# A change to a kernel

A Trainium2 kernel in raw Bass. Each change is traced through the code before it is run; then its result is given, and at the end why.

## The inputs

From the reference program:

~~~python
D_MODEL = 1024
BATCH = 1
SEQ = 512
DEPTH = 1
N_META = 16
BLOCK = 128
PAD = BLOCK - N_META
CHUNK = 64
HG_HEADS = D_MODEL // 128
HG_DK = 128
HG_DV = 128
HG_KDIM = HG_HEADS * HG_DK
HG_WIDTH = HG_HEADS * HG_DV
DA_HEADS = D_MODEL // 128
DA_D = 64
DA_WIDTH = DA_HEADS * 2 * DA_D
ROPE_DIM = DA_D // 4
ROPE_THETA = 500000.0
EPS = 1e-6
PROJ_SIZES = (HG_KDIM, HG_KDIM, HG_WIDTH, HG_WIDTH,
              DA_WIDTH, DA_WIDTH, DA_WIDTH, DA_WIDTH, D_MODEL, D_MODEL)
PROJ_WIDTH = sum(PROJ_SIZES)
kernel_name = "hgrn2_diffattn_gated_hybrid"
_drawn_inputs = setup_inputs
def setup_inputs(seed: int = 0) -> dict:
    key = jax.random.key(seed)
    ks = jax.random.split(key, 14)
    f32 = jnp.float32
    nrm = lambda k, shape, s: jax.random.normal(k, shape, f32) * s
    return {
        "x": nrm(ks[0], (BATCH, SEQ, D_MODEL), 1.0),
        "meta_tokens": nrm(ks[1], (N_META, D_MODEL), 1.0),
        "norm_g": 1.0 + nrm(ks[2], (DEPTH, D_MODEL), 0.02),
        "w_in": nrm(ks[3], (DEPTH, D_MODEL, PROJ_WIDTH), D_MODEL ** -0.5),
        "hg_lb_logits": nrm(ks[4], (DEPTH + 1, HG_KDIM), 0.5),
        "hg_norm_g": 1.0 + nrm(ks[5], (DEPTH, HG_DV), 0.02),
        "da_lambda": nrm(ks[6], (DEPTH, 4, DA_D), 0.1),
        "da_norm_g": 1.0 + nrm(ks[7], (DEPTH, 2 * DA_D), 0.02),
        "w_branch_a": nrm(ks[8], (DEPTH, HG_WIDTH, D_MODEL), HG_WIDTH ** -0.5),
        "w_branch_b": nrm(ks[9], (DEPTH, DA_WIDTH, D_MODEL), DA_WIDTH ** -0.5),
        "w_out": nrm(ks[10], (DEPTH, D_MODEL, D_MODEL), D_MODEL ** -0.5),
        "final_g": 1.0 + nrm(ks[11], (D_MODEL,), 0.02),
    }
def setup_inputs(seed=0):
    import zlib
    import numpy as np
    out = dict(_drawn_inputs(seed))
    spreads = {}
    factors = {'norm_g': 3.44, 'hg_norm_g': 8.0, 'da_norm_g': 8.0, 'final_g': 2.827}
    for name, (base, spread) in spreads.items():
        noise = np.random.default_rng([zlib.crc32(name.encode()), seed]).standard_normal(out[name].shape)
        drawn = base * np.exp(spread * noise) if base else spread * noise
        out[name] = __import__('jax').numpy.asarray(drawn.astype(out[name].dtype))
    for name, factor in factors.items():
        out[name] = (out[name] * factor).astype(out[name].dtype)
    return out
~~~

## The kernel

This version passes the check below. Parts that the changes do not touch are left out, as marked.

~~~python
from dataclasses import dataclass
import numpy as np
import concourse.bass as bass
from concourse import mybir
F32 = mybir.dt.float32
F32R = mybir.dt.float32r
BF16 = mybir.dt.bfloat16
U8 = mybir.dt.uint8
ALU = mybir.AluOpType
ACT = mybir.ActivationFunctionType
AX = mybir.AxisListType
P = 128
D = 1024
SEQ = 512
META = 16
TOK = META + SEQ
KT = D // P
HEADS = D // P
CH = SEQ // P
NT = CH + 1
EPS = 1e-6
LAM_INIT = 0.2
DA_D = 64
SCALE = DA_D ** -0.5
ROPE_DIM = DA_D // 4
ROPE_THETA = 500000.0
NEG = -1e30
# ... lines 28 to 34 stand in the diff
SLOTS = 7
UNIT_SLOTS = 4
SLOT_OF = (0, 2, 3, 1)
SETS = 2
UNITS = 4
PARTS = 7
PAIRS = ((HI, HZ), (AV, AZ), (HF, HQ), (AK, AQ))
PAIRS_A_HEAD = len(PAIRS)
PART_ORDER = (0, 1, 4, 5, 3, 6, 2)
T_ORDER = (1, 5, 2, 4)
BY_VECTOR = (0, 1, 5, 6)
BY_DMA = (3, 2, 4)
FIRST = 2 * UNITS
UNITS_END = FIRST + 2 * UNITS
GATES = KT - 2
HEAD_PAIRS = PAIRS_A_HEAD * HEADS - 2
ALL_PAIRS = HEAD_PAIRS + GATES
B0 = UNITS_END + PARTS * ALL_PAIRS + 1
OPENED = 2 * UNITS
LOWS_OPENED = UNITS + 1
ORDER = [(d, 0) for d in range(4)] + [(d, 1) for d in range(4)] + [(d, j) for d in range(4, KT) for j in range(2)]
BRANCH_UNITS = len(ORDER)
ALL_UNITS = BRANCH_UNITS + 8
Y_BANKS = ((1, 0, 2, 3), (4, 5, 6, 7))
OUT_BANKS = ((1, 4, 0, 5), (2, 6, 3, 7))
SLOTS_FIRST = 8 * UNITS + 4 * PARTS - 2
SLOTS_A_HEAD = 2 * PARTS * PAIRS_A_HEAD
HG_STEPS = ["l1", "l2", "l4", "l8", "l16", "l32", "l64", "keys", "values", "sums", "out", "turn"]
AT_STEPS = ["s0", "s1", "values", "t0", "s2", "a0", "t1", "a1", "t2", "s3", "a2", "t3", "a3", "turn"]
HG, AT = len(HG_STEPS), len(AT_STEPS)
FIRST_HG_AT = dict(zip(HG_STEPS, (2, 6, 10, 14, 17, 20, 23, 27, 29, 31, 35, 51)))
FIRST_AT_AT = dict(zip(AT_STEPS, (16, 16, 28, 31, 32, 34, 34, 36, 37, 40, 43, 48, 50, 57)))
HG_AT = dict(zip(HG_STEPS, (2, 7, 11, 14, 18, 22, 25, 28, 30, 33, 35, 52)))
AT_AT = dict(zip(AT_STEPS, (27, 27, 28, 33, 33, 35, 35, 37, 37, 39, 42, 46, 48, 55)))
@dataclass(frozen=True)
class Pair:
    q: object
    set: int
    loads: object
    gate: int = 0
    fours: object = 0
    adds: object = 0
def pair_of(h, p):
    q, loads = PAIRS_A_HEAD * h - 2 + p, 2 * h + 2 + p // 2
    if p % PAIRS_A_HEAD == PAIRS_A_HEAD - 1:
        return Pair(q, p % 2, loads, 0, h + 1 + p // PAIRS_A_HEAD)
    return Pair(q, p % 2, loads, 0, 0, (PAIRS_A_HEAD - 1) * h + p - 1)
def gate_pair(n):
    return Pair(HEAD_PAIRS + n, n % 2, 2 * HEADS + 2 + n // 2, n, HEADS + n + 1)
def constants():
    ident = np.eye(P, dtype=np.float32)
    q, k = np.arange(P)[:, None], np.arange(P)[None, :]
    bias = np.zeros((P, SEQ), np.float32)
    bias[:, SEQ - P:] = np.where(k <= q, np.float32(0), np.float32(NEG))
# ... lines 89 to 104 left out
    return {"c_ident": ident, "c_bias": bias, "c_masks": masks, "c_rope": rope}
def build(nc, x, meta_tokens, norm_g, w_in, lb_logits, hg_norm_g, da_lambda, da_norm_g,
# ... lines 107 to 141 left out
    ident, o = at("ident", [P, P], F32, o)
# ... lines 143 to 173 left out
    rows_in, o2 = at("rows_in", [2 * HEADS + 2, P], F32, o2)
# ... lines 175 to 189 left out
    lbt = cols(2 * HEADS + 2)
    f_mul, f_neg, f_add, e_0, e_1, e_m = (cols(HEADS) for _ in range(6))
# ... lines 192 to 195 left out
    ps = nc.alloc_psum_tensor("ps", [P, 8, 512], F32)
    def bank(i):
        return ps[:, i, :]
# ... lines 199 to 203 left out
    ident_in, norm_in, meta_in, rows_ready, tables_in = (sem(n) for n in (
        "ident_in", "norm_in", "meta_in", "rows_ready", "tables_in"))
# ... lines 206 to 210 left out
    hi_ready, lo_ready, w_used = sem("hi_ready"), sem("lo_ready"), sem("w_used")
# ... lines 212 to 229 left out
    v_pre, a_pre, g_pre, pe_pre = sem("v_pre"), sem("a_pre"), sem("g_pre"), sem("pe_pre")
    x_half = sem("x_half")
    u_ready_hi, u_ready_lo = sem("u_ready_hi"), sem("u_ready_lo")
    x_squared, x_ms, x_rstd, x_normed, x_turned = (sem(n) for n in (
        "x_squared", "x_ms", "x_rstd", "x_normed", "x_turned"))
# ... lines 235 to 249 left out
    def used(pr, j):
        return UNITS_END + PARTS * pr.q + PART_ORDER.index(j) + 1 + (PARTS if j == 4 else 0)
    def blk(a, i):
        return a[:, i // 2, i % 2 * BLK:(i % 2 + 1) * BLK]
    def part_at(a, j):
        return blk(a, PART_ORDER.index(j))
# ... lines 256 to 274 left out
    def unit_hi(act, r, loads, slot, free, negate=False):
        act.wait_ge(w_loaded[r], 16 * loads)
        if free is not None:
            act.wait_ge(w_used, free)
        act.activation(w_hi[:, slot, :], raw_at(r), ACT.Copy).then_inc(hi_ready, 1)
        if negate:
            act.activation(w_lo[:, slot, :], raw_at(r), ACT.Copy, scale=-1.0).then_inc(unit_neg, 1)
    def unit_lo(eng, n, r, slot, ready):
        eng.wait_ge(hi_ready, n)
        eng.tensor_tensor(w_lo[:, slot, :], raw_at(r), w_hi[:, slot, :].bitcast(F32), ALU.subtract).then_inc(ready, 1)
    def part_hi(act, pr, *js):
        for j in js:
            if j == 5:
                act.wait_ge(sum2_made, pr.q + 1)
            elif j == 6:
                act.wait_ge(sum4_made, pr.q + 1)
            elif j == 1:
                act.wait_ge(s1_added[pr.set], sets_done(pr))
            elif j == 2:
                act.wait_ge(s3_added[pr.set], sets_done(pr))
            elif j == 4:
# ... lines 296 to 327 left out
    def hg(h, step):
        return HG * (h + 1) + HG_STEPS.index(step) + 1
    def atn(h, step):
        return AT * (h + 1) + AT_STEPS.index(step) + 1
# ... lines 332 to 342 left out
    with block:
        @block.sync
        def _(sp):
# ... lines 346 to 379 left out
            for i in range(CH):
# ... lines 381 to 383 left out
                elif i == 1:
                    columns(0, HF, 0)
            columns(0, HQ, 1)
            sp.dma_start(rows_in[0:2 * HEADS, :], lb_logits.rearrange("r (h p) -> (r h) p", p=P)) \
                .then_inc(rows_ready, 16)
            sp.dma_start(rows_in[2 * HEADS:2 * HEADS + 1, :], hg_norm_g).then_inc(rows_ready, 16)
            sp.dma_start(rows_in[2 * HEADS + 1:2 * HEADS + 2, :], da_norm_g).then_inc(rows_ready, 16)
# ... lines 391 to 398 left out
            sp.wait_ge(lo_ready, 1)
            columns(0, HI, 0)
            sp.wait_ge(lo_ready, 2)
            columns(0, HZ, 1)
            sp.wait_ge(lo_ready, 3)
            columns(0, AV, 2)
            sp.wait_ge(lo_ready, 4)
            columns(0, AZ, 3)
            sp.wait_ge(lo_ready, LOWS_OPENED)
# ... lines 408 to 414 left out
            with sp.Fori(0, HEADS - 2) as i:
                loads_of_head(i + 1, False)
            loads_of_head(HEADS - 1, True)
            for n in range(GATES):
                before = gate_pair(n - 2) if n >= 2 else pair_of(HEADS - 1, n + 2)
# ... lines 420 to 422 left out
            for u, (d, j) in enumerate(ORDER):
# ... lines 424 to 429 left out
                else:
                    sp.wait_ge(lo_ready, LOWS_OPENED + u - 3)
                load(u % 4, (w_branch_a, w_branch_b)[j][d:d + 1, :, :])
            for half in range(2):
                for c in range(4):
                    u = BRANCH_UNITS + 4 * half + c
                    sp.wait_ge(lo_ready, LOWS_OPENED + u - 3)
# ... lines 437 to 446 left out
        def _(pool):
# ... lines 448 to 451 left out
            for n, i in enumerate(X_ORDER):
# ... lines 453 to 482 left out
                for pr, after, ahead in ((p_0, p_1_, p_2), (p_1_, p_2, p_3)):
                    add_part(pr, 4)
                    add_part(after, 3)
                    add_s3(ahead)
                    add_part(after, 2)
                    add_s1(ahead)
                second_half_of(h)
            def second_half_of(h):
                p_2, p_3, p_4, p_5 = (pair_of(h, 2), pair_of(h, 3), pair_of(h + 1, 0), pair_of(h + 1, 1))
                add_part(p_2, 4)
                rstd_pow(2 * h + 1)
                add_s3(p_4)
                add_part(p_3, 3)
                add_s1(p_4)
                add_part(p_3, 2)
                rstd_pow(2 * h + 2)
                add_part(p_4, 3)
                add_s3(p_5)
                add_part(p_4, 2)
                add_s1(p_5)
            add_unit(0, 1, 1)
            add_unit(1, 2, 2)
            add_unit(2, 3, 3)
            p_2, p_3 = pair_of(0, 2), pair_of(0, 3)
            add_s3(p_2)
            add_s1(p_2)
            add_part(p_2, 3)
            add_s3(p_3)
            add_part(p_2, 2)
            add_s1(p_3)
            second_half_of(0)
            with pool.Fori(0, HEADS - 1) as i:
                head(i + 1)
            for n in range(2, GATES):
                add_s3(gate_pair(n))
                add_s1(gate_pair(n))
            for j in BY_DMA:
                pool.wait_ge(part_added[j], 16 * (3 * HEADS - 2 if j == 4 else HEAD_PAIRS + 1))
            for r in range(SETS):
                pool.wait_ge(s3_added[r], sets_done(gate_pair(GATES - SETS + r)))
                pool.wait_ge(s1_added[r], sets_done(gate_pair(GATES - SETS + r)))
            pool.drain()
            for t in range(CH):
                pool.wait_ge(o_ms, t + 1)
                pool.tensor_tensor(rstd[:, t:t + 1], ms[:, t:t + 1], half_neg[:, 0:1], ALU.pow).then_inc(o_rstd, 1)
        @block.tensor
        def _(pe):
            def three(dst, w, rhs, start, stop):
                pe.matmul(dst, w[0], rhs[0], start=start, stop=False, skip_group_check=True)
                pe.matmul(dst, w[0], rhs[1], start=False, stop=False, skip_group_check=True)
                return pe.matmul(dst, w[1], rhs[0], start=False, stop=stop, skip_group_check=True)
            def turn_x(n):
                i = X_ORDER[n]
                if n == 0:
# ... lines 537 to 546 stand in the diff
                                         ident[0:META, 0:META])
                    else:
                        if (n, k) == (0, KT // 2):
                            pe.wait_ge(x_normed, 1)
                        t = pe.transpose(bank(4 + 2 * (i % 2) + k // 4)[:, (k % 4) * P:(k % 4 + 1) * P],
                                         x_in[:, i, k * P:(k + 1) * P], ident[:, :])
                t.then_inc(x_turned, 1)
            def recurrent_out(s, b):
                if s == 1:
                    t = bank(2)[:, b * HALF:(b + 1) * HALF]
                else:
                    t = ps[:, b, b * META:META + HALF]
                return t.rearrange("p (c t) -> p c t", t=P) if b else t
            def recurrent_in(s, b, k):
                if b:
                    return tuple(backwards(a, k) for a in (uT_hi, uT_lo))
                return tuple(a[:, k, META if s == 1 else 0:META + HALF] for a in (uT_hi, uT_lo))
            def section(s, slot, ks):
                for k in ks:
                    w = tuple(a[:, slot, k * P:(k + 1) * P] for a in (w_hi, w_lo))
                    if s in (0, 1, 4):
                        for b in range(2):
                            last = three(recurrent_out(s, b), w, recurrent_in(s, b, k), k == 0 and (s, b) != (1, 1),
                                         k == KT - 1)
                    elif s % 2 == 0:
                        for b in range(2):
                            rhs = tuple(a[:, k, b * (TOK // 2):(b + 1) * (TOK // 2)] for a in (uT_hi, uT_lo))
                            last = three(PAIR[:, b, :], w, rhs, k == 0, k == KT - 1)
                    else:
                        rhs = tuple(a[:, k, META:TOK] for a in (uT_hi, uT_lo))
                        last = three(bank(2), w, rhs, k == 0, k == KT - 1)
                    if k % 4 == 3:
                        last.then_inc(w_used, 1)
            def unit(j, k):
                if k == 0:
                    if j == 0:
                        pe.wait_ge(lo_ready, LOWS_OPENED)
                        pe.wait_ge(sec_taken, UNITS - 1)
                    else:
                        pe.wait_ge(unit_added[j - 1], 16)
                    if j == 1:
                        pe.wait_ge(sec_taken, UNITS)
                    elif j == 2:
                        pe.wait_ge(sec_taken, UNITS + 1)
                    elif j == 3:
                        pe.wait_ge(gate_ready, 3)
                section(4 + j, j, [k])
            def part(pr, j, half, meta):
                from_ = 0 if meta else META
                if half == 0:
                    pe.wait_ge(*low_done(pr, j))
                    if j == 0 and not (isinstance(pr.q, int) and pr.q == 0):
                        pe.wait_ge(c11_taken, pr.q)
                    elif j == 1 and not (isinstance(pr.q, int) and pr.q == 0):
                        pe.wait_ge(c12_out, pr.q)
                    elif j == 5:
                        pe.wait_ge(seeded, pr.q + 1)
                    elif j == 2:
                        pe.wait_ge(p50_saved, pr.q + 1)
                    elif j == 6:
                        pe.wait_ge(p1_saved, pr.q + 1)
                    elif j == 4:
                        pe.wait_ge(c22_out, pr.q + 1)
                for k in (2 * half, 2 * half + 1):
                    if j in (0, 3):
                        dst = bank(0)[:, from_:META + HALF]
                        rhs = tuple(a[:, (0 if j == 0 else KT // 2) + k, from_:META + HALF] for a in (uT_hi, uT_lo))
                    elif j == 6:
                        dst = bank(2)[:, 0:HALF]
                        rhs = tuple(a[:, KT // 2 + k, META + HALF:TOK] for a in (uT_hi, uT_lo))
                    else:
                        dst = bank(2)[:, 0:HALF] if j == 1 else chain_of(pr)
                        rhs = tuple(a[:, T_ORDER.index(j), k, :] for a in (t_hi, t_lo))
                    w = tuple(part_at(a, j)[:, k * P:(k + 1) * P] for a in (w_hi, w_lo))
                    last = three(dst, w, rhs, j in (0, 1) and k == 0, k == KT // 2 - 1)
                if half == 1:
                    last.then_inc(w_used, skipped(pr, j) + 1)
            def skipped(pr, j):
                if isinstance(pr.q, int) and (pr.q, j) == (0, 1):
                    return 1
                return 0
            def first_pairs(step):
                steps = [(pair_of(0, 2), j) for j in PART_ORDER if j != 4]
                steps += [(pair_of(0, 2) if j == 4 else pair_of(0, 3), j) for j in PART_ORDER]
                pr, j = steps[step // 2]
                if step == 0:
                    pe.wait_ge(sec_taken, UNITS + 2)
                elif step == 2:
                    pe.wait_ge(gate_ready, 4)
                if pr.q == 0 and step % 2 == 0 and j in T_ORDER:
                    pe.wait_ge(t_ready, T_ORDER.index(j) + 1)
                part(pr, j, step % 2, True)
            def half_section(s, half):
                pe.wait_ge(lo_ready, s + 1)
                pe.wait_ge(u_ready_lo, (3, NT)[half])
                for k in range(KT):
                    last = three(recurrent_out(s, half), tuple(a[:, s + 3 & 3, k * P:(k + 1) * P] for a in (w_hi, w_lo)),
                                 recurrent_in(s, half, k), k == 0, k == KT - 1)
                    if half == 1 and k % 4 == 3:
                        last.then_inc(w_used, 1)
# ... lines 647 to 658 stand in the diff
            half_section(1, 1)
            for s in range(2, UNITS):
                pe.wait_ge(lo_ready, s + 1)
                pe.wait_ge(sec_taken, s - 1)
                section(s, s + 3 & 3, range(KT))
            def level(h, e):
                dst = bank(level_bank(e))
                if e == 1:
                    pe.wait_ge(k_ready, h + 1)
                    pe.wait_ge(og_ready, 2 * h + 1)
                    for c in range(CH):
                        mm = pe.matmul(ps[:, B_S + c // 2, (c % 2) * 192:(c % 2 + 1) * 192],
                                       kk[:, META + c * P:META + (c + 1) * P], q_1[:, c, :], start=True, stop=True)
                    mm.then_inc(hg_done, 1)
                    return
                pe.wait_ge(lvl_ready, 7 * h + e - 1)
                if e > 3:
                    pe.wait_ge(lvl_taken, 7 * h + e - 2)
                elif e == 3:
                    pe.wait_ge(og_ready, 2 * h + 2)
                if e == 7:
                    if isinstance(h, int) and h == 0:
                        pe.wait_ge(sec_taken, UNITS + 1)
                    else:
                        pe.wait_ge(c11_taken, pair_of(h, 0).q + 1)
                    pe.transpose(dst[0:META, 256:256 + P], vT_a[:, 0:META], ident[:, :])
                m = LEVELS[e - 1]
                for i in range(CH // 2):
                    mm = pe.matmul(walk(dst, i * P // 2, (P, 2), (m, P // (2 * m)), (1, m)),
                                   k_mix[:, i, :],
                                   walk(qq[:, i * P:], m, (HALF - m, 2), (2 * m, P // (2 * m)), (1, m)),
                                   start=True, stop=True)
                mm.then_inc(hg_done, 1)
            def keys_token_major(h):
                pe.wait_ge(lvl_ready, 7 * h + 7)
                pe.wait_ge(lvl_taken, 7 * h + 7)
                for c in range(CH - 1):
                    pe.transpose(bank(B_A)[:, c * P:(c + 1) * P],
                                 kk[:, META + c * P:META + (c + 1) * P], ident[:, :])
                pe.transpose(bank(B_A)[0:META, (CH - 1) * P:], kk[:, 0:META], ident[:, :]).then_inc(hg_done, 1)
            def values_token_major(vT, b, done):
                for c in range(CH):
                    mm = pe.transpose(bank(b)[:, c * P:(c + 1) * P],
                                      vT[:, META + c * P:META + (c + 1) * P], ident[:, :])
                mm.then_inc(done, 1)
            def state_sums(h):
                pe.wait_ge(va_ready, h + 1)
                g = bank(B_A)
                for c in range(CH - 1):
                    pe.matmul(g[:, (c + 1) * P:(c + 2) * P], k_tok[:, c, :], v_a[:, c, :], start=True, stop=True)
                pe.matmul(g[:, 0:P], k_tok[:, CH - 1, :], v_a[:, CH, :], start=True, stop=True) \
                    .then_inc(hg_done, 1)
            def outputs(h):
                pe.wait_ge(st_ready, h + 1)
                if not (isinstance(h, int) and h == 0):
                    pe.wait_ge(c21_taken, pair_of(h, 1).q + 1)
# ... lines 715 to 719 left out
            def turn(h, branch, b, done):
# ... lines 721 to 723 left out
                for c in range(CH):
                    dst = bank(b)[:, c * P:(c + 1) * P]
                    mm = pe.transpose(dst[:, ::-1] if branch == 0 and c >= CH // 2 else dst, on[:, c, :], ident[:, :])
                mm.then_inc(done, 1)
            def scores(h, b):
# ... lines 729 to 731 left out
                elif b > 1:
# ... lines 733 to 754 left out
            def turn_probs(h, b):
                pe.wait_ge(p_ready, 4 * h + b + 1)
                p = e1[:, b % 2, :]
                if b == 0:
                    pe.wait_ge(vb_ready, h + 1)
                    pe.transpose(bank(B_T)[0:META, 256:256 + P], vT_b[:, 0:META], ident[:, :])
                else:
                    pe.wait_ge(pT_ready, 4 * h + b)
                for j in range(b + 1):
                    pe.transpose(bank(B_T)[:, j * P:(j + 1) * P], p[:, META + j * P:META + (j + 1) * P],
                                 ident[:, :])
                dst = bank(B_T if b < CH - 1 else B_A)[0:META, 3 * P:]
                pe.transpose(dst, p[:, 0:META], ident[:, :]).then_inc(at_done, 1)
# ... lines 768 to 832 left out
            with pe.Fori(0, HEADS - 2) as i:
                head(i + 1, False)
            head(HEADS - 1, True)
            for n in range(GATES):
                if n == 0:
                    pe.wait_ge(og_ready, 2 * HEADS + 1)
                    pe.wait_ge(nb_ready, 4 * HEADS)
                for j in PART_ORDER:
                    for half in range(2):
                        if j != 4:
                            part(gate_pair(n), j, half, False)
                        elif n > 0:
                            part(gate_pair(n - 1), j, half, False)
                        else:
                            part(pair_of(HEADS - 1, PAIRS_A_HEAD - 1), j, half, False)
            branches = (oa_hi, oa_lo), (ob_hi, ob_lo)
            pe.wait_ge(oalo_ready, 4)
            for u, (d, j) in enumerate(ORDER):
                if u == 0:
                    pe.wait_ge(c21_taken, ALL_PAIRS - 1)
                elif u == 1:
                    pe.wait_ge(c11_taken, ALL_PAIRS)
                elif u == 2:
                    pe.wait_ge(c12_out, ALL_PAIRS)
                elif u == 3:
                    pe.wait_ge(c21_taken, ALL_PAIRS)
                elif (d, j) == (0, 1):
# ... lines 860 to 862 left out
                pe.wait_ge(lo_ready, LOWS_OPENED + u + 1)
# ... lines 864 to 868 left out
                    for half in range(2):
                        part(gate_pair(GATES - 1), 4, half, False)
            pe.wait_ge(y_taken, 2 * KT - 4)
            def project(j, c, t):
                for k in range(2):
                    mt = tuple(a[:, 2 * c + k, t * P:(t + 1) * P] for a in (m_hi, m_lo))
                    ws = tuple(a[:, SLOT_OF[c], 512 * k:512 * (k + 1)] for a in (w_hi, w_lo))
                    last = three(bank(OUT_BANKS[j][t]), mt, ws, c == 0 and k == 0, c == 3 and k == 1)
                return last
            for c in range(4):
                pe.wait_ge(lo_ready, LOWS_OPENED + BRANCH_UNITS + c + 1)
                pe.wait_ge(mlo_ready, 2 * c + 2)
                for t in range(CH):
                    last = project(0, c, t)
                    if c == 3 and t < CH - 1:
                        last.then_inc(o_done, 1)
                last.then_inc(w_used, 2)
            pe.wait_ge(y_taken, 2 * KT)
            for t in range(CH):
                for c in range(4):
                    if t == 0:
                        pe.wait_ge(lo_ready, LOWS_OPENED + BRANCH_UNITS + 4 + c + 1)
                    last = project(1, c, t)
                last.then_inc(o_done, 1)
        @block.scalar
        def _(act):
            act.dma_start(ident[:, :], c_ident).then_inc(ident_in, 16)
            act.dma_start(x_in[0:META, CH, :], meta_tokens).then_inc(meta_in, 16)
            act.wait_ge(g_pre, 1)
            act.activation(warm, half_neg, ACT.Square)
            act.sem_inc(og_ready, 2)
            act.sem_inc(hg_done, HG)
            act.sem_inc(at_done, AT)
            act.sem_inc(gate_ready, 2)
            def square_x(n):
                i = X_ORDER[n]
                m = P if i < CH else META
                act.wait_ge(*((x_loaded[i], 16) if i < CH else (meta_in, 16)))
                if n > 0:
                    act.wait_ge(x_squared, n)
                act.activation(x_sq[0:m, :], x_in[0:m, i, :], ACT.Square, accum_out=ss[0:m, i:i + 1]) \
                    .then_inc(x_squared, 1)
            def turned_x(n):
                i = X_ORDER[n]
                act.wait_ge(x_turned, n + 1)
                if i == CH:
                    act.activation(uT_hi[:, :, 0:META], bank(3)[:, 0:KT * META].rearrange("p (k t) -> p k t", k=KT),
                                   ACT.Copy).then_inc(u_ready_hi, 1)
                    return
                for g in range(2):
                    ins = act.activation(uT_hi[:, 4 * g:4 * g + 4, META + i * P:META + (i + 1) * P],
                                         bank(4 + 2 * (i % 2) + g).rearrange("p (k t) -> p k t", k=4), ACT.Copy)
                ins.then_inc(u_ready_hi, 1)
            square_x(0)
# ... lines 923 to 937 stand in the diff
            act.activation(e_0, e_0, ACT.Exp).then_inc(a_pre, 1)
            act.activation(e_1, e_1, ACT.Exp).then_inc(a_pre, 1)
            pair = lambda t: t.rearrange("p (b t) -> p b t", b=2)
            def first_take(s):
                act.wait_ge(w_used, 2 * s + 2)
                if s == 0:
                    act.activation(kk[:, 0:META], ps[:, 0, 0:META], ACT.Tanh, scale=0.5)
                    act.activation(pair(kk[:, META:]), ps[:, 0:2, META:META + HALF], ACT.Tanh, scale=0.5) \
                        .then_inc(sec_taken, 1)
                    act.wait_ge(sec_taken, 1)
                    act.sem_inc(k_tanh, 1)
                elif s == 1:
                    act.activation(q_1[:, :, 0:P], bank(2).rearrange("p (c t) -> p c t", c=CH), ACT.Copy) \
                        .then_inc(sec_taken, 1)
                elif s == 2:
                    act.activation(pair(kT[:, :]), PAIR, ACT.Copy).then_inc(sec_taken, 1)
                else:
                    act.activation(qT[:, :], bank(2), ACT.Copy).then_inc(sec_taken, 1)
            def take_first(s):
                act.wait_ge(w_used, FIRST + 2 * (s - 4) + 2)
                if s == 4:
                    act.activation(vT_a[:, 0:META], ps[:, 0, 0:META], ACT.Copy)
                    act.activation(pair(vT_a[:, META:]), ps[:, 0:2, META:META + HALF], ACT.Copy).then_inc(sec_taken, 1)
                elif s == 6:
                    act.activation(pair(vT_b[:, :]), PAIR, ACT.Copy).then_inc(sec_taken, 1)
                else:
                    act.wait_ge(gate_ready, 2 if s == 5 else 3)
                    act.activation(th_z[:, :], bank(2), ACT.Tanh, scale=0.5).then_inc(th_ready, 1)
            def t_high(i, sum_, n):
                act.wait_ge(sum_, n)
                act.activation(t_hi[:, i, :, :], t_raw[:, i, :, :], ACT.Copy).then_inc(t_hi_ready, 1)
            act.wait_ge(g_pre, 5)
            unit_hi(act, 3, 1, 2, None)
            first_take(0)
            unit_hi(act, 0, 2, 0, 4)
            first_take(1)
            t_high(0, t1_sum, 3)
            first_take(2)
            unit_hi(act, 1, 2, 1, 6, True)
            t_high(1, t2_sum, 2)
            first_take(3)
            def save_p1(pr):
                act.wait_ge(w_used, used(pr, 1))
                act.wait_ge(c22_out, pr.q)
                act.activation(p_1[:, :], bank(2)[:, 0:HALF], ACT.Copy).then_inc(p1_saved, 1)
            def save_p50(pr):
                act.wait_ge(w_used, used(pr, 5))
                act.wait_ge(c12_out, pr.q)
                act.activation(p_50[:, :], chain_of(pr), ACT.Copy).then_inc(p50_saved, 1)
            def seed(pr, normed=None):
                act.wait_ge(w_used, used(pr, 0))
                if normed is not None:
                    act.wait_ge(on_ready, normed)
                if not (isinstance(pr.q, int) and pr.q < 2):
# ... lines 992 to 1044 left out
            def c_11(h, p, last):
# ... lines 1046 to 1051 left out
                elif p == 1:
                    act.wait_ge(at_done, atn(h - 1, "t0"))
                    act.activation(vT_b[:, 0:META + HALF], src, ACT.Copy).then_inc(c11_taken, 1)
                elif p == 2:
# ... lines 1056 to 1066 left out
            def c_21(h, p, last):
# ... lines 1068 to 1073 left out
                elif last:
                    gate_21(p - 2, pr)
                elif p == 2:
# ... lines 1077 to 1098 left out
            def first_head():
                p_2, p_3, p_4 = pair_of(0, 2), pair_of(0, 3), pair_of(1, 0)
                unit_hi(act, 2, 2, 2, FIRST, True)
                t_high(3, t4_sum, 2)
                unit_hi(act, 3, 2, 3, 2, True)
# ... lines 1104 to 1223 left out
            with act.Fori(0, HEADS - 2) as i:
                head(i + 1, False)
            head(HEADS - 1, True)
            def branch_hi(u):
# ... lines 1228 to 1233 left out
                unit_hi(act, raw, loads, SLOT_OF[raw], free)
# ... lines 1235 to 1237 left out
            for n in range(GATES):
                pr = gate_pair(n)
                before = gate_pair(n - 1) if n > 0 else pair_of(HEADS - 1, 3)
# ... lines 1241 to 1259 left out
                if more:
                    part_hi(act, more, 3)
                    if n < 4:
                        act.wait_ge(og_ready, 2 * HEADS + 2)
# ... lines 1264 to 1284 left out
                if j + t > 0:
                    act.wait_ge(o_sq, CH * j + t)
                act.activation(y_sq[:, :], y_out[:, t, 512 * j:512 * (j + 1)], ACT.Square,
                               accum_out=(ss, ss2)[j][:, t:t + 1]).then_inc(o_sq, 1)
            def finish_left(t):
                act.wait_ge(o_gained, t + 1)
                act.wait_ge(o_rstd, t + 1)
                act.activation(y_out[:, t, 0:512], y_out[:, t, 0:512], ACT.Copy, scale=rstd[:, t:t + 1]) \
                    .then_inc(y_left, 1)
                act.wait_ge(y_left, t + 1)
                act.dma_start(out[t * P:(t + 1) * P, 0:512], y_out[:, t, 0:512]).then_inc(left_stored, 16)
            for t in range(CH):
                square_out(0, t)
            for t in range(CH):
                square_out(1, t)
                finish_left(t)
        @block.vector
        def _(dve):
            own = [0]
            def pre(ins):
                own[0] += 1
                ins.then_inc(v_pre, 1)
                return own[0]
            def norm_x(n):
                i = X_ORDER[n]
                m = P if i < CH else META
                dve.wait_ge(x_rstd, n + 1)
                if n == 0:
                    dve.wait_ge(norm_in, 16)
                    for half, ready in enumerate((x_half, x_normed)):
                        part = x_in[:, i, 512 * half:512 * (half + 1)]
                        dve.scalar_tensor_tensor(part, part, rstd[:, i:i + 1], g_in[:, 512 * half:512 * (half + 1)],
                                                 ALU.mult, ALU.mult).then_inc(ready, 1)
                    return
                dve.scalar_tensor_tensor(x_in[0:m, i, :], x_in[0:m, i, :], rstd[0:m, i:i + 1], g_in[0:m, :],
                                         ALU.mult, ALU.mult).then_inc(x_normed, 1)
            def mean_x(n):
                i = X_ORDER[n]
                m = P if i < CH else META
                dve.wait_ge(x_squared, n + 1)
                dve.tensor_scalar(ms[0:m, i:i + 1], ss[0:m, i:i + 1], 1.0 / D, EPS, ALU.mult, ALU.add) \
                    .then_inc(x_ms, 1)
            def turned_x(n):
                i = X_ORDER[n]
                dve.wait_ge(u_ready_hi, n + 1)
                if i == CH:
                    dve.tensor_tensor(uT_lo[:, :, 0:META], bank(3)[:, 0:KT * META].rearrange("p (k t) -> p k t", k=KT),
                                      uT_hi[:, :, 0:META].bitcast(F32), ALU.subtract).then_inc(u_ready_lo, 1)
                    return
                for g in range(2):
                    lo, hi = (a[:, 4 * g:4 * g + 4, META + i * P:META + (i + 1) * P] for a in (uT_lo, uT_hi))
                    ins = dve.tensor_tensor(lo, bank(4 + 2 * (i % 2) + g).rearrange("p (k t) -> p k t", k=4),
                                            hi.bitcast(F32), ALU.subtract)
                ins.then_inc(u_ready_lo, 1)
# ... lines 1339 to 1360 stand in the diff
            dve.wait_ge(v_pre, 2)
            pre(dve.tensor_reduce(lam2, lam_pr[:, :, :], AX.X, ALU.add))
            pre(dve.tensor_tensor(e_m, lbt[:, 0:HEADS], lbt[:, HEADS:2 * HEADS], ALU.max))
            dve.wait_ge(v_pre, 4)
            pre(dve.tensor_tensor(e_0, lbt[:, 0:HEADS], e_m, ALU.subtract))
# ... lines 1366 to 1371 stand in the diff
            pre(dve.tensor_scalar(neg_lam, neg_lam, LAM_INIT, None, ALU.subtract))
            dve.wait_ge(g_pre, 5)
            dve.wait_ge(a_pre, 3)
            n = pre(dve.tensor_tensor(e_1, e_0, e_1, ALU.add))
            dve.wait_ge(v_pre, n)
            n = pre(dve.reciprocal(e_m, e_1))
            dve.wait_ge(v_pre, n)
            n = pre(dve.tensor_tensor(e_1, e_0, e_m, ALU.mult))
            dve.wait_ge(v_pre, n)
            pre(dve.tensor_scalar(f_mul, e_1, -0.5, 0.5, ALU.mult, ALU.add))
            n = pre(dve.tensor_scalar(f_neg, e_1, 0.5, -0.5, ALU.mult, ALU.add))
            dve.wait_ge(v_pre, n)
            n = pre(dve.tensor_tensor(f_add, e_1, f_mul, ALU.add))
            dve.wait_ge(v_pre, n)
            unit_lo(dve, 4, 3, 2, lo_ready)
            half_1, half_2 = slice(META, META + HALF), slice(META + HALF, TOK)
            k_1, k_2 = slice(0, KT // 2), slice(KT // 2, KT)
            dve.wait_ge(u_ready_lo, NT)
            t1, t2, t3, t4 = (t_raw[:, i, :, :] for i in range(4))
            dve.tensor_tensor(t1, uT_hi[:, k_1, half_1].bitcast(F32), uT_hi[:, k_1, half_2].bitcast(F32),
                              ALU.subtract).then_inc(t1_sum, 1)
            dve.wait_ge(t1_sum, 1)
            dve.tensor_tensor(t1, t1, uT_lo[:, k_1, half_1].bitcast(F32), ALU.add).then_inc(t1_sum, 1)
            dve.wait_ge(t1_sum, 2)
            dve.tensor_tensor(t1, t1, uT_lo[:, k_1, half_2].bitcast(F32), ALU.subtract).then_inc(t1_sum, 1)
            unit_lo(dve, 5, 0, 0, lo_ready)
            t_of, at_ = {1: f[:, META:]}, 0
            for m in (2, 4, 8, 16, 32, 64, 128):
                t_of[m] = tt[:, at_:at_ + SEQ // m]
                at_ += SEQ // m
            to_end = tt[:, TOK - META:TOK]
            OWN = 60
            def opening(h, mark, chain):
                if isinstance(h, int) and h == 0:
                    dve.wait_ge(k_tanh, 1)
                    dve.wait_ge(sec_taken, 2)
                    dve.tensor_scalar(f[:, :], kk[:, :], f_mul[:, 0:1], f_add[:, 0:1], ALU.mult, ALU.add)
                    chain(dve.tensor_scalar(kk[:, :], kk[:, :], f_neg[:, 0:1], f_mul[:, 0:1], ALU.mult, ALU.add))
                else:
                    dve.wait_ge(f_ready, h)
                    dve.wait_ge(c21_taken, pair_of(h - 1, 2).q + 1)
                    dve.wait_ge(c22_out, pair_of(h - 1, 2).q + 1)
                dve.wait_ge(hg_done, hg(h - 1, "out"))
                odd = walk(q_1[:, 0, :], 1, (2 * (P + P // 2) - 1, 2), (P + P // 2, 2), (2, P // 2))
                dve.tensor_tensor(q_1[:, :, P:].rearrange("p (r i) t -> p r i t", r=2), odd,
                                  walk(f[:, META:], 1, (HALF - 1, 2), (P, 2), (2, P // 2)), ALU.mult).then_inc(k_ready, 1)
                mark(dve.tensor_tensor_scan(to_end[:, META - 2::-1], f[:, META - 1:0:-1], f[:, META - 1:0:-1], 1.0,
                                            ALU.mult, ALU.bypass))
                mark(dve.tensor_tensor(qq[:, :].rearrange("p (c t) -> p c t", c=CH), q_1[:, :, 0:P],
                                       f[:, META:].rearrange("p (c t) -> p c t", c=CH), ALU.mult))
            first = [0]
            def first_mark(ins):
                first[0] += 1
                ins.then_inc(dve_own, 1)
# ... lines 1426 to 1470 left out
            def head(h, last):
# ... lines 1472 to 1480 left out
                def c_22(p, before=False):
# ... lines 1482 to 1485 left out
                    elif last:
                        dst = gates_at(p - 2)[1][:, HALF:]
                    elif p == 2:
# ... lines 1489 to 1494 left out
                def c_12(p):
# ... lines 1496 to 1499 left out
                    elif p == 1:
                        dve.wait_ge(at_done, atn(h - 1, "t0"))
                        dst = vT_b[:, META + HALF:]
                    elif last:
                        dst = gates_at(p - 2)[0][:, HALF:]
                    elif p == 2:
# ... lines 1506 to 1510 left out
                    elif p == 3:
# ... lines 1512 to 1520 left out
                def next_level(m, taken=None):
                    chained()
                    if m > 1:
                        dve.wait_ge(lvl_ready, 7 * h + LEVELS.index(m))
# ... lines 1525 to 1539 left out
                    if m == 1:
                        chain(dve.tensor_tensor(
                            aa[:, :, :].rearrange("p (r i) t -> p r i t", r=2), first_products[:, :, :, 0:P],
                            walk(ident[:, :], 0, (0, 2), (0, 2), (1, P)), ALU.mult))
                    if m > 1 and taken != 0:
                        dve.wait_ge(lvl_taken, 7 * h + LEVELS.index(m))
# ... lines 1546 to 1633 left out
                def states():
                    dve.wait_ge(hg_done, hg(h, "sums"))
                    chain(dve.tensor_copy(st[:, 0, :], bank(B_A)[:, 0:P]))
                    for c in range(CH - 1):
                        ins = dve.scalar_tensor_tensor(st[:, c + 1, :], st[:, c, :], t_of[128][:, c:c + 1],
# ... lines 1639 to 1801 left out
            with dve.Fori(0, HEADS - 2) as i:
                head(i + 1, False)
            head(HEADS - 1, True)
            def branch_lo(u):
                unit_lo(dve, OPENED + u + 1, u % 4, SLOT_OF[u % 4], lo_ready)
# ... lines 1807 to 1812 left out
            for n in range(GATES):
                pr = gate_pair(n)
                before = gate_pair(n - 1) if n > 0 else pair_of(HEADS - 1, 3)
# ... lines 1816 to 1840 left out
            def merge(d):
# ... lines 1842 to 1844 left out
                for b in range(2):
                    if b == 1:
                        dve.wait_ge(w_used, B0 + 2 * ORDER.index((d, 1)) + 2)
                    else:
                        dve.wait_ge(w_used, B0 + 2 * ORDER.index((d, 0)) + 2)
# ... lines 1850 to 1915 left out
~~~

## The check

Each version is built for the chip and then run in the instruction-level simulator with its race detector on. The run must end, and the outputs must be finite and agree with the reference within bounds. A version can fail by a data race, a semaphore race, a deadlock, NaN or inf, wrong values, a read of memory that it has not written, or a refusal by the build. The simulator fills memory that was never written with NaN and refuses most reads of bytes that still belong to an earlier tile.

## Change 1, to the kernel above

~~~diff
--- before.py
+++ after.py
@@ -28,7 +28,7 @@
 HUGE = 3e38
 LEVELS = [1 << i for i in range(7)]
 SCRATCH = 4096
-X_ORDER = (0, 1, CH, 2, 3)
+X_ORDER = (0, CH, 1, 2, 3)
 HQ, HF, HI, HZ, AQ, AK, AV, AZ, GA, GB = (i * D for i in range(10))
 UNIT = 1024
 BLK = 512
@@ -537,10 +537,8 @@
                     pe.wait_ge(x_half, 1)
                 else:
                     pe.wait_ge(x_normed, n + 1)
-                if i == CH:
-                    pe.wait_ge(v_pre, 1)
-                elif n > 2:
-                    pe.wait_ge(u_ready_lo, n - 2)
+                if i in (2, 3):
+                    pe.wait_ge(u_ready_lo, X_ORDER.index(i - 2) + 1)
                 for k in range(KT):
                     if i == CH:
                         t = pe.transpose(bank(3)[:, k * META:(k + 1) * META], x_in[0:META, CH, k * P:(k + 1) * P],
@@ -647,12 +645,12 @@
             pe.wait_ge(ident_in, 16)
             turn_x(0)
             turn_x(1)
+            turn_x(2)
             pe.wait_ge(rows_ready, 48)
             pe.transpose(bank(3)[:, 256:256 + 2 * HEADS + 2], rows_in[:, :], ident[0:2 * HEADS + 2, 0:2 * HEADS + 2]) \
                 .then_inc(pe_pre, 1)
-            turn_x(2)
+            half_section(0, 0)
             turn_x(3)
-            half_section(0, 0)
             turn_x(4)
             half_section(1, 0)
             half_section(0, 1)
@@ -923,15 +921,15 @@
             square_x(1)
             square_x(2)
             turned_x(0)
+            unit_hi(act, 0, 1, 3, None)
+            turned_x(1)
             square_x(3)
-            turned_x(1)
-            unit_hi(act, 0, 1, 3, None)
             turned_x(2)
             square_x(4)
+            unit_hi(act, 1, 1, 0, None)
+            unit_hi(act, 2, 1, 1, None)
             turned_x(3)
-            unit_hi(act, 1, 1, 0, None)
             turned_x(4)
-            unit_hi(act, 2, 1, 1, None)
             act.wait_ge(v_pre, 3)
             act.activation(lam2, lam2, ACT.Exp).then_inc(a_pre, 1)
             act.wait_ge(v_pre, 6)
@@ -1339,22 +1337,20 @@
             mean_x(0)
             norm_x(0)
             mean_x(1)
+            mean_x(2)
             norm_x(1)
-            mean_x(2)
+            norm_x(2)
             turned_x(0)
+            unit_lo(dve, 1, 0, 3, lo_ready)
+            turned_x(1)
             mean_x(3)
-            norm_x(2)
+            turned_x(2)
+            mean_x(4)
             norm_x(3)
+            norm_x(4)
             dve.wait_ge(pe_pre, 1)
             pre(dve.tensor_copy(lbt, bank(3)[:, 256:256 + 2 * HEADS + 2]))
-            turned_x(1)
-            unit_lo(dve, 1, 0, 3, lo_ready)
-            turned_x(2)
-            mean_x(4)
-            norm_x(4)
-            turned_x(3)
             unit_lo(dve, 2, 1, 0, lo_ready)
-            turned_x(4)
             unit_lo(dve, 3, 2, 1, lo_ready)
             dve.wait_ge(tables_in, 64)
             pre(dve.tensor_tensor(lam_pr[:, :, :], lam_in[:, 0:4:2, :], lam_in[:, 1:4:2, :], ALU.mult))
@@ -1366,6 +1362,8 @@
             pre(dve.tensor_tensor(e_1, lbt[:, HEADS:2 * HEADS], e_m, ALU.subtract))
             pre(dve.tensor_scalar(gain_a, lbt[:, 2 * HEADS:2 * HEADS + 1], 0.5, None, ALU.mult))
             pre(dve.tensor_scalar(gain_b, lbt[:, 2 * HEADS + 1:2 * HEADS + 2], 0.5 * (1.0 - LAM_INIT), None, ALU.mult))
+            turned_x(3)
+            turned_x(4)
             dve.wait_ge(a_pre, 1)
             n = pre(dve.tensor_tensor(neg_lam, lam2[:, 1:2], lam2[:, 0:1], ALU.subtract))
             dve.wait_ge(v_pre, n)
~~~

### Trace

1. Hunks in order.
 - `X_ORDER` becomes (0, 4, 1, 2, 3). Position 1 is now the meta tile and position 2 is tile 1.
 - `turn_x` drops `wait_ge(v_pre, 1)` for meta and `u_ready_lo >= n - 2`. Tiles 2 and 3 now wait on `u_ready_lo >= X_ORDER.index(i - 2) + 1`. Banks 3 to 7.
 - PE order becomes turns 0, 1, 2, the rows transpose (bank 3, columns 256 to 273, `pe_pre`), `half_section(0, 0)`, turn 3, turn 4.
 - ACT reorders `turned_x`, `square_x` and `unit_hi`. Semaphores `u_ready_hi`, `x_squared`, `hi_ready`.
 - DVE reorders `mean_x`, `norm_x`, `turned_x` and `unit_lo`, with the `lbt` copy after `norm_x(4)`.
 - DVE's `turned_x(3)` and `turned_x(4)` move behind the `gain_b` line.

2. Banks 4 to 7. Tile 0 uses 4,5; tile 1 uses 6,7; tile 2 uses 4,5; tile 3 uses 6,7. Tile 2 waits `u_ready_lo >= index(0)+1 = 1`, which is DVE's `turned_x(0)`; that itself waited on `u_ready_hi` 1, so both readers are done. Tile 3 waits for `index(1)+1 = 3`, which is `turned_x(2)`, tile 1. Both reuses are ordered.

3. Does `half_section(0, 0)` read complete operands? It waits `u_ready_lo` 3, meaning tile 0, meta and tile 1, which fill columns 0 to 271, exactly `0:META + HALF`. It also waits `lo_ready` 1, from `unit_lo(dve, 1, 0, 3, ...)` into slot 0+3&3 = 3. It writes bank 0, untouched so far by the turns.

4. Can the new order deadlock? DVE `turned_x(0)` needs ACT `turned_x(0)`, which needs PE turn 0 and `x_half`. `unit_lo` 1 needs `hi_ready` 1, right after ACT's `turned_x(0)`. DVE `turned_x(1)` needs `x_turned` 2, which needs `x_normed` 2, issued earlier. `mean_x(3)` needs `x_squared` 4, from `square_x(3)` behind ACT's `turned_x(1)`. `turned_x(2)` needs `x_turned` 3 and `x_normed` 3, issued earlier. `mean_x(4)` follows `square_x(4)`. `norm_x(3)` and `norm_x(4)` precede the `pe_pre` wait, and PE sends `pe_pre` after turn 2. ACT's `turned_x(3)` and `turned_x(4)` need PE turns 3 and 4, gated by `u_ready_lo` 3 and `x_normed` 4 and 5, all earlier. `a_pre` 1 is waited on after DVE's `turned_x(4)`, while ACT needs only `v_pre` 3 for it. No cycle among the printed lines; the Pool rstd loop is left out.

5. Counts of `v_pre`: the `lbt` copy is still first, `lam_pr` second, so `v_pre` 2, 3, 4 and 6 keep their meanings. `u_ready_lo` still ends at 5, and `half_section(0, 1)` waits for NT = 5.

6. Bank 3 is the remaining place. Formerly the rows transpose came first, `lbt` was copied, and the meta transposes waited on `v_pre` 1. Now meta goes first: `bank(3)[:, k * META:(k + 1) * META]`, columns 0 to 127, then `x_turned` 2. The readers are ACT's `act.activation(uT_hi[:, :, 0:META], bank(3)[:, 0:KT * META]...)` and DVE's subtraction from the same region, which increments `u_ready_lo` to 2.

7. What holds PE's rows transpose, `pe.transpose(bank(3)[:, 256:...])`, behind those reads? PE passes turn 2, whose wait is `x_normed` 3. DVE issues `norm_x(2)` before `turned_x(0)` and `turned_x(1)`, so that value says nothing of the meta read. Tile 1 is outside (2, 3), so turn 2 has no `u_ready_lo` wait. Then comes `rows_ready` 48, counted by three loads on SP; the printed SP lines show no wait on `u_ready_lo` before them, and lines 346 to 379 and 381 to 383 are left out. The first wait implying the meta reads, `u_ready_lo` 3 in `half_section`, stands after the transpose.

8. Do disjoint columns save it? Both outputs cover all 128 partitions of one 2 KiB bank. The Trainium skill's PSUM page says a TensorE write and a ScalarE or VectorE access in one bank and quadrant collide even at different columns, and need a semaphore by bank. ACT can be reading meta, or be delayed by `unit_hi(act, 0, 1, 3, None)`'s `w_loaded` wait, while PE writes; DVE's read is later still. The two sides are unordered.

9. Later bank 3 use: DVE's `lbt` copy waits `pe_pre`, and `u_ready_lo` 5 comes after it on DVE's FIFO, before PE's later sections. That side is ordered.

10. Weighing: values would be right by columns, and no deadlock or unwritten read appears. The one fault is the PE write to bank 3 against the ACT and DVE meta reads, its old guard removed with nothing put in its place. The forecast is a PSUM bank conflict reported by the race detector.

Verdict before the run: it fails with a data race (chance of passing: 17 in 100).

### Result

The version failed with a data race.

~~~text
PsumBankConflict: PSUM bank conflict (core 0): PE WRITE(ps) and the earlier Activation READ(ps) both use PSUM bank 3, partitions 0-31, and nothing orders them: the earlier instruction is Activation instruction #10 and engine PE is only synchronized with Activation instructions through #6.
Prior Instruction I-3807 : ACT Activation wait:S[x_turned]>=2 out=[dt.float32r@uT_hi_49_set:[[4224, 128], [528, 8], [1, 16]]] in=[dt.float32@ps_set+1536:[[4096, 128], [1, 128]], 0, 1, 0] func=ActivationFunctionType.Copy  update:S[u_ready_hi]++1
Current Instruction I-743 :  PE Matmult wait:S[rows_ready]>=48 out=[dt.float32@ps_set+1792:[[4096, 128], [1, 18]]] in=[dt.float32@ident_74_set:[[128, 18], [1, 18]], dt.float32@rows_in_100_set:[[128, 18], [1, 128]]] start_tensor_calc=True stop_tensor_calc=True is_transpose=True tile_size=(32, 128) tile_position=(0, 0)  update:S[pe_pre]++1
~~~

## Trying a fix

Steps 7 and 8 found it: I-743, the rows transpose, waits only on `rows_ready` 48, while I-3807 reads meta from bank 3; PE knows Activation through #6, not #10. A wait for `u_ready_lo` 2 there covers both readers, since DVE's subtraction follows `u_ready_hi` 2.

~~~diff
--- before.py
+++ after.py
@@ -647,4 +647,5 @@
             turn_x(1)
             turn_x(2)
+            pe.wait_ge(u_ready_lo, 2)
             pe.wait_ge(rows_ready, 48)
             pe.transpose(bank(3)[:, 256:256 + 2 * HEADS + 2], rows_in[:, :], ident[0:2 * HEADS + 2, 0:2 * HEADS + 2]) \
~~~

`u_ready_lo` 2 is DVE's `turned_x(1)`, which follows ACT's meta read, so both reads precede the transpose. The wait closes no printed cycle: DVE reaches that increment before its `pe_pre` wait, and `turn_x(2)` is already issued. No count changes. A fault hidden in left-out SP and Pool lines remains possible, but later bank reuse is ordered by printed waits, so passing is likely. Chance of passing: 88 in 100.

The patched version passed the check.

The run confirms that a PE wait for the meta subtraction removes the bank 3 conflict and that the added wait closes no cycle; the patched version was not run on a chip. The patch cures the fault and keeps the change's order. The transpose could instead go behind `half_section(0, 0)`, which waits for a later count; that was not tried.

## Why change 1 failed

The deciding rule is in the message and on the Trainium skill's PSUM page: two engines in one bank and quadrant need an order even at disjoint columns. The passing kernel transposed the rows first and held the meta transposes with `pe.wait_ge(v_pre, 1)`, after the `lbt` copy. On a chip an overlap in time would raise `PSUM_COLLISION`, and reads could return wrong data; not run.

The trace in hindsight. The forecast was right, and by the right cause. Step 7 decided it, and step 8 added that disjoint columns do not help. Step 7 left open whether the unseen SP lines tie `rows_ready` to the reads; the message settles that for ACT. It does not name the DVE read, but that read follows the ACT read through `u_ready_hi` 2, so PE, not synchronized with the ACT read, is not ordered behind the DVE read either. The patch's wait covers both. Step 4's finding of no cycle, with the Pool loop unseen, agrees with the patched version, which keeps that order and ran to its end.

To carry over. When PE work that shares a PSUM bank is reordered, list for each moved write every ACT and DVE read or write of that bank in the same quadrants, whatever the columns, and find the wait that orders the two. A guard written for the old order may protect only that order.
